# A change to a kernel

A Trainium2 kernel in raw Bass. Each change is traced through the code before it is run; then its result is given, and at the end why.

## The inputs

From the reference program:

~~~python
D_MODEL = 1024
BATCH = 1
SEQ = 256
DEPTH = 1
PLE_DIM = 256
D_POOL = 512
POOL_WINDOWS = (2, 4, 8, 16)
N_POOL_GROUPS = len(POOL_WINDOWS)
POOL_GROUP = D_POOL // N_POOL_GROUPS
D_ATTN = D_MODEL - D_POOL
N_HEADS = 8
HEAD_DIM = D_ATTN // N_HEADS
MOBA_BLOCK = 256
MOBA_TOPK = 3
Q_CHUNK = 32
NUM_BUCKETS = 32
MAX_DISTANCE = 128
D_FF = 2816
CONV_WIDTH = 3
EPS = 1e-6
D_IN = D_POOL + 3 * D_ATTN
DEPTH_2 = 2
N_MEM = 256
N_MIXERS = 3
HEAD_DIM_2 = 64
MIX_HEADS = 12
MIX_WIDTH = MIX_HEADS * HEAD_DIM_2
XA_HEADS = 4
XA_WIDTH = XA_HEADS * HEAD_DIM_2
OUT_IN = MIX_WIDTH + XA_WIDTH
ROPE_THETA = 500000.0
ROT_DIM = HEAD_DIM_2 // 4
LN_EPS = 1e-5
RMS_EPS = 1e-6
DEEPNORM_ALPHA = (2.0 * DEPTH_2) ** 0.25
DEEPNORM_BETA = (8.0 * DEPTH_2) ** -0.25
NSA_KV_HEADS = 4
NSA_GROUP = MIX_HEADS // NSA_KV_HEADS
NSA_KV_WIDTH = NSA_KV_HEADS * HEAD_DIM_2
CMP_LEN = 32
CMP_STRIDE = 16
CMP_HIDDEN = 128
SEL_BLOCK = 64
SEL_TOPK = 16
WINDOW = 512
NSA_QBLOCK = 32
MLA_Q_RANK = 256
def setup_inputs(seed=0):
    out = dict(first_inputs(seed))
    for name, value in second_inputs(seed + 1).items():
        if name != "x":
            out[name + "_2"] = value
    return out
def setup_inputs(seed=0):
    import zlib
    import numpy as np
    out = dict(_drawn_inputs(seed))
    spreads = {}
    factors = {'conv_b': 3.584,
     'nsa_cmp_pe_2': 6.227,
     'mla_q_norm_2': 8.0,
     'mla_kv_norm_2': 8.0,
     'moe_b_grp_2': 6.314,
     'moe_b_exp_2': 8.0}
    for name, (base, spread) in spreads.items():
        noise = np.random.default_rng([zlib.crc32(name.encode()), seed]).standard_normal(out[name].shape)
        drawn = base * np.exp(spread * noise) if base else spread * noise
        out[name] = __import__('jax').numpy.asarray(drawn.astype(out[name].dtype))
    for name, factor in factors.items():
        out[name] = (out[name] * factor).astype(out[name].dtype)
    return out
~~~

## The kernel

This version passes the check below. Parts that the changes do not touch are left out, as marked.

~~~python
from contextlib import ExitStack
import numpy as np
import concourse.bass as bass
from concourse import mybir
F32 = mybir.dt.float32
F32R = mybir.dt.float32r
I32 = mybir.dt.int32
ALU = mybir.AluOpType
ACT = mybir.ActivationFunctionType
AX = mybir.AxisListType
T, D = 256, 1024
KC = 8
# ... lines 13 to 16 left out
CAP = 64
# ... lines 18 to 28 left out
def constants():
# ... lines 30 to 56 left out
    return np.ascontiguousarray(np.concatenate(
        [ident, causal, np.ascontiguousarray(cok).reshape(128, 30), row,
         (p < np.arange(128)[None, :]).astype(np.float32), np.ones((128, 128), np.float32),
         np.broadcast_to(np.arange(CAP, dtype=np.float32) - 1000.0, (128, CAP)),
         np.concatenate([np.eye(CAP)] * 2)], axis=1), np.float32), onehot
C_ID, C_MASK, C_COK, C_INV, C_CNT, C_RANK, C_UP, C_ONE, C_IOTA = 0, 128, 384, 414, 438, 502, 506, 634, 762
C_TWO = C_IOTA + CAP
C_ALL = C_TWO + CAP
# ... lines 65 to 72 left out
        self.psum, self.full_sem, self.evac_sem = psum, full, evac
# ... lines 74 to 120 left out
def build(nc, ins, out, const, onehot, scratch):
    ctx = ExitStack()
    with ctx:
# ... lines 124 to 160 left out
        psum = [ctx.enter_context(nc.psum_tensor(f"ps{i}", [128, 512], F32)) for i in range(8)]
# ... lines 162 to 170 left out
        with ExitStack() as same:
            hTr, yTr = (same.enter_context(nc.sbuf_tensor(n, [128, KC, T], F32R)) for n in ("hTr", "yTr"))
# ... lines 173 to 255 left out
        y_parts = [yTr[:, 4 * i:4 * i + 4, :].rearrange("p c t -> p (c t)") for i in range(2)]
# ... lines 257 to 264 left out
        turned, middle = ring[:, 0:512], ring[:, 512:1024]
# ... lines 266 to 317 left out
        slot_gate = sm(8)
# ... lines 319 to 397 left out
        def half_number(kind, p, ee, ab):
            return 4 * BLOCKS.index((kind, p)) + 2 * ab + ee
        def half_source(i, n):
            (kind, p), ab, ee = BLOCKS[n // 4], n // 2 % 2, n % 2
            w = ins[{"g": "moe_w_gate_2", "u": "moe_w_up_2", "d": "moe_w_down_2"}[kind]][i, 2 * p + ee]
# ... lines 403 to 422 left out
        def half_view(i, kind, p, ee, ab):
            a = halves[i][half_number(kind, p, ee, ab) % NHALF]
            return a.rearrange("p (c n) -> p c n", n=1024 if kind == "d" and p < 7 else 512)
        def down_view(i, p, ee, f, hf):
            if p == 7:
                return half_view(i, "d", p, ee, hf)[:, f, :]
            return half_view(i, "d", p, ee, f // 2)[:, f % 2, hf * 512:hf * 512 + 512]
# ... lines 430 to 540 left out
                j.update(J=count, q0=tiles[-1], todo=[(q, s) for q, sp in enumerate(j["S"]) for s in range(sp[2] // 128)])
                tiles.append(tiles[-1] + len(j["S"]))
# ... lines 543 to 551 left out
        def sync_program(e):
# ... lines 553 to 614 left out
            e.wait_ge(*B.full("h2b", 1))
            e.dma_start(pin, ins["p"][0, 0].rearrange("(t p) d -> p t d", p=128)).then_inc(s_p, 16)
            for i in range(2):
                for w, name in enumerate(("ln_g_2", "ln_b_2")):
                    e.dma_start(lncols[:, i, w, :].rearrange("p (j c) -> p j c", c=NEAR),
                                ins[name][i, 0].rearrange("(j p c) -> p j c", p=128, c=NEAR)).then_inc(s_ln, 16)
            for name in names[names.index("up3"):names.index("oa1") + 1]:
                load(name)
            def expert_half(i, n):
                src = half_source(i, n)
                dst = halves[i][n % NHALF]
                if len(src.shape) == 3:
                    dst = dst.rearrange("p (j n) -> p j n", j=src.shape[1])
                e.dma_start(dst, src).then_inc(s_wh[n % NHALF], 16)
            def expert_loads(i, held, after):
                s = s_m[i]
                for n in range(NHALF):
                    if i == 0 and n == 1:
                        e.wait_ge(*B.full("qt", 2))
                    elif i == 0 and n == 2:
                        e.wait_ge(*consumed(held[0]))
                    elif i == 0 and n == 4:
                        e.wait_ge(*B.full("pt", 5))
                    elif i == 0 and n == 9:
                        e.wait_ge(*consumed(held[1]))
                    elif i == 1 and n in (1, 3):
                        e.wait_ge(*consumed(held[n // 2]))
                    elif i == 1 and n == 5:
                        e.wait_ge(*B.full("mt5", 1))
                    if n == 5:
                        e.wait_ge(s_pv, (40, 72)[i])
                    elif n == 8:
                        e.wait_ge(s_pv, (48, 80)[i])
                    elif n == 11:
                        e.wait_ge(*consumed(held[2]))
                    elif n == 13:
                        e.wait_ge(s_pc, 2 * units[name_of[held[2]]]["pieces"][1])
                    elif n == 18:
                        e.wait_ge(*B.full(f"lg{i}1", 0))
                    expert_half(i, n)
# ... lines 655 to 661 stand in the diff
                    expert_half(i, n)
                if after:
                    e.wait_ge(s["wf"], last_use(11, 12))
                    load(after[2], False)
                    e.wait_ge(s["wf"], last_use(2, 3))
                    load(after[0], False)
                    e.wait_ge(s["wf"], last_use(9, 10))
                    load(after[1], False)
                e.br(f"rest{i}_sp")
                nc.switch_bb(f"rest{i}_sp", before[i])
            expert_loads(0, ("n5", "oa0", "oa1"), ("m0", "m1", "ob0"))
            for name in ("uq", "ukv", "ob1"):
                load(name)
            expert_loads(1, ("uq", "ukv", "ob1"), ())
            e.wait_ge(s_x[0], 7)
            e.dma_start(out[0, 0:128, :], x[:, 0, :]).then_inc(s_out, 16)
            for hf in range(2):
                e.wait_ge(s_x[1], 7 + hf)
                e.dma_start(out[0, 128:256, hf * 512:hf * 512 + 512], x[:, 1, hf * 512:hf * 512 + 512]).then_inc(s_out, 16)
            e.wait_ge(s_out, 48)
            e.br("end_sp")
            for i in range(2):
                nc.switch_bb(f"many{i}_sp", before[i])
                s, after = s_m[i], (("m0", "m1", "ob0"), ())[i]
                for n in range(NHALF, 96):
                    kind, p = BLOCKS[(n - NHALF) // 4]
                    if kind == "d":
                        e.wait_ge(s["dn"], 2 * p + 2)
                    else:
                        e.wait_ge(s["uf"], 8 * p + 8)
                    expert_half(i, n)
                if after:
                    e.wait_ge(s["dn"], 16)
                    for name in after:
                        load(name, False)
                e.br(f"rest{i}_sp")
            nc.switch_bb("end_sp", before[1])
        def tensor_program(e):
            before = {}
            def claim(stage, i):
# ... lines 702 to 1030 left out
                for q in range(4):
                    h, t = 2 * c + q // 2, q % 2
                    ins_ = e.transpose(bk[0:NCMP, q * 128:q * 128 + 128], pc3[t][:, h, :], ident)
                ins_.then_inc(B.sem_full("pt", c))
            await_empty("ks", "kw", "xq", "xh", "cc1")
            attention(1)
            await_empty("o1")
            out_proj("oa", (yTr, hTr), first_piece("oa0"))
            def experts(i):
                s = s_m[i]
                e.wait_ge(B.evac_sem[4], settled[f"moe{i}"][4])
                for t, hf in ((0, 0), (0, 1), (1, 0), (1, 1)):
                    if t and hf:
                        keep_on(psum[4], 1)
                    e.wait_ge(*B.empty(("oa", "ob")[i], 2 * hf + t))
                    bk = claim(f"xr{i}{t}", hf)
                    for q in range(NEAR):
                        ins_ = e.transpose(bk[:, q * 128:q * 128 + 128], z[:, t, 512 * hf + q:512 * hf + 512:NEAR], ident)
                    ins_.then_inc(B.sem_full(f"xr{i}{t}", hf))
                for t in range(2):
                    bk = claim(f"lg{i}{t}", 0)
                    for hf in range(2):
                        e.wait_ge(*B.empty(f"xr{i}{t}", hf))
                        for k in range(4 * hf, 4 * hf + 4):
                            ins_ = e.matmul(bk[:, 0:20], xT[:, k, t * 128:t * 128 + 128], wge[:, i, k, :],
                                            start=(k == 0), stop=(k == KC - 1))
                    ins_.then_inc(B.sem_full(f"lg{i}{t}", 0))
                bk = claim(f"ct{i}", 0)
                keep_on(psum[4], 4)
                e.wait_ge(s_sel, i + 1)
                up, one = cst[:, C_UP:C_UP + 128], cst[:, C_ONE:C_ONE + 128]
                for col, m, l, t, first, last in ((0, 128, up, 0, True, True), (16, 128, one, 0, True, False),
                                                  (16, 128, up, 1, False, True), (32, 1, one[:, 0:1], 0, True, False),
                                                  (32, 1, one[:, 0:1], 1, False, True)):
                    ins_ = e.matmul(bk[0:m, col:col + 16], l, pick[:, t, :, :].rearrange("p g j -> p (g j)"),
                                    start=first, stop=last)
                ins_.then_inc(B.sem_full(f"ct{i}", 0))
                keep_on(psum[4], 3)
                for b, d in enumerate(settled[f"moe{i}"]):
                    e.wait_ge(B.evac_sem[b], d)
# ... lines 1071 to 1077 stand in the diff
                e.sem_inc(s_join, 1)
                e.br(f"rest{i}_pe")
                nc.switch_bb(f"rest{i}_pe", before[i])
            def few_tokens(i, s):
                def gather(m, hf):
                    if m == 0:
                        e.wait_ge(s_pos, i + 1)
                        e.wait_ge(s_xh, 4 * i + 2 * hf + 2)
                    elif hf == 0:
                        e.wait_ge(s["pl"], m)
                        e.wait_ge(s["y0"], 2 * (2 * m - 1))
                        e.wait_ge(s["y1"], 2 * (2 * m - 1))
                    else:
                        e.wait_ge(s["xa"], 2 * m + 1)
                        e.wait_ge(s["xb"], 2 * m + 1)
                    for part in (x_hi, x_lo):
                        if m == 0 and part is x_lo:
                            e.wait_ge(s_xl, 4 * i + 2 * hf + 2)
                        for b in range(2):
                            for c in range(2):
                                for t in range(2):
                                    ins_ = e.matmul(gathered(m, hf, b)[:, c * 256:c * 256 + 256],
                                                    x_block(t, 4 * hf + 2 * b + c, part), one_hots[:, t, :],
                                                    start=(part is x_hi and c == 0 and t == 0),
                                                    stop=(part is x_lo and c == 1 and t == 1), skip_group_check=True)
                            if part is x_lo:
                                ins_.then_inc(s["ga"])
                def project(kind, p, bank):
                    if kind == "g" and p:
                        e.wait_ge(s["bb"], p)
                        e.wait_ge(s["gv"], 2 * p)
                    for ab in range(2):
                        e.wait_ge(s["xa"], 2 * (p // 2) + ab + 1)
                        e.wait_ge(s["xb"], 2 * (p // 2) + ab + 1)
                        for ee in range(2):
                            e.wait_ge(*half_loaded(i, half_number(kind, p, ee, ab)))
                        for c in range(4):
                            for ee in range(2):
                                k = 4 * ab + c
                                o = p % 2 * 128 + ee * 64
                                ins_ = e.matmul(bank[64 * ee:64 * ee + 64, :], xg[:, k, o:o + 64],
                                                half_view(i, kind, p, ee, ab)[:, c, :], start=(k == 0), stop=(k == 7))
                        ins_.then_inc(s["wf"])
                def slots_of(p):
                    e.wait_ge(s["sl"], p + 1)
                    e.wait_ge(s_gate, i + 1)
                    table = [one_hots[:, t, p % 2 * 128:p % 2 * 128 + 128].bitcast(F32) for t in range(2)]
                    for t in range(2):
                        e.transpose(psum[0][:, t * 128:t * 128 + 128], table[t], ident)
                    for t in range(2):
                        ins_ = e.matmul(psum[0][:, 256:258], table[t], gate[:, t, 2 * p:2 * p + 2],
                                        start=(t == 0), stop=(t == 1))
                    ins_.then_inc(s["wb"])
                def down(p):
                    e.wait_ge(s["ht"], p + 1)
                    e.wait_ge(s["xa"], 2 * min(4, (p + 1) // 2 + 1))
                    e.wait_ge(s["xb"], 2 * min(4, (p + 1) // 2 + 1))
                    for part in range(2):
                        for ee in range(2):
                            e.wait_ge(*half_loaded(i, half_number("d", p, ee, part)))
                        if p < 7:
                            blocks = [(f, hf, 0, 512) for f in (2 * part, 2 * part + 1) for hf in range(2)]
                        else:
                            blocks = [(f, part, c, w) for c, w in last_columns(part) for f in range(4)]
# ... lines 1142 to 1148 stand in the diff
                        ins_.then_inc(s["wf"])
                def last_scatter():
                    e.wait_ge(s["bb"], 8)
                    done = 14
                    for hf in range(2):
                        for c, w in last_columns(hf):
                            done += 1
                            e.wait_ge(s["y0"], done)
                            e.wait_ge(s["y1"], done)
                            for t in range(2):
# ... lines 1159 to 1165 stand in the diff
                    for hf in range(2):
                        e.wait_ge(s["y0"], 2 * p + hf + 1)
                        e.wait_ge(s["y1"], 2 * p + hf + 1)
                        for t in range(2):
                            for part in range(2):
                                ins_ = e.matmul(psum[4 + 2 * t + hf][:, :], hots[:, p % 2, t * 128:t * 128 + 128],
                                                y_parts[part][:, hf * 512:hf * 512 + 512], start=(p == 0 and part == 0),
                                                stop=(p == 7 and part == 1))
                        ins_.then_inc(s["sc"])
                gather(0, 0)
                gather(0, 1)
                keep_on(psum[1], 2)
                for p in range(8):
                    if p:
                        e.wait_ge(s["sl"], p)
                    project("g", p, psum[0])
                    if p:
                        down(p - 1)
                        slots_of(p)
                        e.wait_ge(s["ht"], p)
                    project("u", p, psum[1])
                    if p == 0:
                        slots_of(p)
                    if p in (1, 3, 5):
                        gather(p // 2 + 1, 0)
                    if p:
                        scatter(p - 1)
                    if p in (1, 3, 5):
                        gather(p // 2 + 1, 1)
                    e.wait_ge(s["hm"], p + 1)
                    for f in range(4):
                        ins_ = e.transpose(psum[1][:, f * 128:f * 128 + 128], middle[:, hidden_rows(p, f)], ident)
                    ins_.then_inc(s["tf"])
                down(7)
                last_scatter()
            def many_tokens(i, s):
                for b in range(4):
                    e.wait_ge(s["yx"], b % 2 + 1)
                    for q in range(4):
                        ins_ = e.transpose(psum[4 + b][:, q * 128:q * 128 + 128],
                                           x[:, b % 2, b // 2 * 512 + q:b // 2 * 512 + 512:NEAR], ident)
# ... lines 1207 to 1224 left out
                for ex in range(16):
                    p, ee = ex // 2, ex % 2
                    for kind in "gu":
                        for ab in range(2):
                            e.wait_ge(*half_loaded(i, half_number(kind, p, ee, ab)))
# ... lines 1230 to 1235 left out
                    for f in range(4):
# ... lines 1237 to 1240 left out
                        for gv in range(2):
                            for c in range(KC):
                                wv = half_view(i, "gu"[gv], p, ee, c // 4)
# ... lines 1244 to 1321 left out
            for i in range(2):
                nc.switch_bb(f"many{i}_pe", before[i])
# ... lines 1324 to 1327 left out
                e.br(f"rest{i}_pe")
            nc.switch_bb("end_pe", before[1])
        def vector_program(e):
# ... lines 1331 to 1713 left out
                e.wait_ge(s_xh, 4 * i + 2 * j + t + 1)
                e.scalar_tensor_tensor(as_rows(x_lo[:, t, :])[:, :, m], by_rows(half), rstd[:, t:t + 1],
                                       as_rows(x_hi[:, t, :])[:, :, m].bitcast(F32), ALU.mult,
                                       ALU.subtract).then_inc(s_xl)
            def experts(i):
                s = s_m[i]
                oh4 = ohg.unsqueeze(3).broadcast_to([128, 2, 4, 4])
                for t in range(2):
                    e.wait_ge(*B.full(f"lg{i}{t}", 0))
                    e.scalar_tensor_tensor(scores[:, 5 * t:5 * t + 5, 3:7],
                                           B.ap(f"lg{i}{t}", 0)[:, 0:20].rearrange("p (g j) -> p g j", j=4), rstd[:, t:t + 1],
                                           shift[:, t, :].rearrange("p (g j) -> p g j", j=4), ALU.mult,
                                           ALU.add).then_inc(B.sem_empty(f"lg{i}{t}", 0))
                for t in range(2):
                    e.wait_ge(*B.empty(f"lg{i}{t}", 0))
                score = scores[:, :, 3:7]
                own.step(e.tensor_tensor(beaten[:, :, :, 0:3], rivals(0), score.unsqueeze(3).broadcast_to([128, 10, 4, 3]),
                                         ALU.is_ge))
                own.step(e.tensor_tensor(beaten[:, :, :, 3:6], rivals(4), score.unsqueeze(3).broadcast_to([128, 10, 4, 3]),
                                         ALU.is_gt))
                settle()
                own.step(e.tensor_reduce(tmp_all[:, 240:280], beaten.rearrange("p g j d -> p (g j) d"), AX.X, ALU.add))
                settle()
                own.step(e.tensor_scalar(ohg, place[:, :, 0, :], 1.0, None, ALU.is_lt))
                settle()
                e.scalar_tensor_tensor(pick, place[:, :, 1:5, :], 2.0, oh4, ALU.is_lt, ALU.mult).then_inc(s_sel)
                low_part(i, 0, 0)
                b = B.ap(f"ct{i}", 0)
                e.wait_ge(*B.full(f"ct{i}", 0))
                own.step(e.tensor_reduce(most, b[0:1, 32:48], AX.X, ALU.max))
                settle()
                e.tensor_copy(most_i, most).then_inc(s_most)
                e.scalar_tensor_tensor(pos, pick.rearrange("p t g j -> p (t g j)"), -1000.0, b[:, 0:32],
                                       ALU.mult, ALU.add).then_inc(B.sem_empty(f"ct{i}", 0))
                e.wait_ge(*B.empty(f"ct{i}", 0))
                places(0).then_inc(s_pos)
                low_part(i, 0, 1)
                for t in range(2):
                    low_part(i, 1, t)
                e.wait_ge(s_most, i + 1)
# ... lines 1754 to 1760 stand in the diff
                e.drain()
                e.sem_inc(s_join, 1)
                e.br(f"rest{i}_dve")
                nc.switch_bb(f"rest{i}_dve", before[i])
            iota = cst[:, C_IOTA:C_IOTA + CAP]
            def places(m):
                return e.tensor_tensor(one_hots[:, :, :].rearrange("p t (e s) -> p t e s", e=4),
                                       iota.unsqueeze(1).unsqueeze(1).broadcast_to([128, 2, 4, CAP]),
                                       pos.rearrange("p (t e) -> p t e", t=2)[:, :, 4 * m:4 * m + 4].unsqueeze(3)
                                       .broadcast_to([128, 2, 4, CAP]), ALU.is_equal)
            def gates(i):
                own.step(e.tensor_reduce(gmax, scores[:, :, 3:7], AX.X, ALU.max))
                settle()
                e.tensor_tensor(soft, scores[:, :, 3:7], gmax.unsqueeze(2).broadcast_to([128, 10, 4]), ALU.subtract).then_inc(s_gx)
                e.wait_ge(s_sel, i + 1)
                e.wait_ge(s_gw, i + 1)
                weights = soft.rearrange("p (t g) j -> p t g j", t=2)
                own.step(e.tensor_reduce(gs, weights[:, :, 0, :], AX.X, ALU.add))
                own.step(e.tensor_tensor(gate.rearrange("p t (g j) -> p t g j", g=4), weights[:, :, 1:5, :], pick, ALU.mult))
                settle()
                own.step(e.tensor_reduce(m1, gate, AX.X, ALU.add))
                settle()
                own.step(e.tensor_tensor(m1, m1, gs, ALU.mult))
                settle()
                own.step(e.reciprocal(m2, m1))
                settle()
                e.tensor_tensor(gate, gate, m2.unsqueeze(2).broadcast_to([128, 2, 16]), ALU.mult).then_inc(s_gate)
            def residual(i, scale):
                e.wait_ge(s_r, 32 * (i + 1))
                for t in range(2):
                    if scale:
                        ins_ = e.scalar_tensor_tensor(x[:, t, :], x[:, t, :], rstd[:, t:t + 1], z[:, 0, :], ALU.mult, ALU.mult)
                    else:
                        ins_ = e.tensor_tensor(x[:, t, :], x[:, t, :], z[:, 0, :], ALU.mult)
                    own.step(ins_)
                settle()
                for t in range(2):
                    own.step(e.tensor_tensor(x[:, t, :], x[:, t, :], z[:, 1, :], ALU.add))
                settle()
            def finish_experts(i, full):
                for t, hf in ((0, 0), (1, 0), (0, 1)):
                    add_stats(f"mo{i}", 2 * t + hf, t, hf, full(hf))
                rooted = variance(0)
                add_stats(f"mo{i}", 3, 1, 1, full(1))
                rooted = rooted, variance(1)
                for t in range(2):
                    layer_norm(t, 3 + i, rooted[t])
            def few_tokens(i, s):
                def keep_slots(p):
                    e.wait_ge(s["wb"], p + 1)
                    if p >= 2:
                        e.wait_ge(s["sc"], 2 * (p - 2) + 2)
                    e.tensor_copy(hots[:, p % 2, :], psum[0][:, 0:256]).then_inc(s["bb"])
                    for ee in range(2):
                        e.tensor_copy(slot_gate[64 * ee:64 * ee + 64, p:p + 1],
                                      psum[0][64 * ee:64 * ee + 64, 256 + ee:257 + ee]).then_inc(s["gv"])
                def keep(m, hf):
                    e.wait_ge(s["ga"], 4 * m + 2 * hf + 2)
                    if m:
                        e.wait_ge(s["wf"], block_done("u", 2 * m - 1))
                    for c in range(2):
                        k = 4 * hf + 2 + c
                        ins_ = e.tensor_scalar(xg[:, k, :], gathered(m, hf, 1)[:, c * 256:c * 256 + 256], lncols[:, i, 0, k:k + 1],
                                               lncols[:, i, 1, k:k + 1], ALU.mult, ALU.add)
                    ins_.then_inc(s["xb"])
                def keep_down(p):
                    e.wait_ge(s["gv"], 2 * p + 2)
                    for hf in range(2):
                        part = slice(hf * 512, hf * 512 + 512)
                        e.wait_ge(s["y0"], 2 * p + hf + 1)
                        e.scalar_tensor_tensor(y_parts[1][:, part], psum[2 + hf][:, :], slot_gate[:, p:p + 1],
                                               y_parts[0][:, part].bitcast(F32), ALU.mult,
                                               ALU.subtract).then_inc(s["y1"])
                def last_down():
                    e.wait_ge(s["gv"], 16)
                    done = 14
                    for hf in range(2):
                        for c, w in last_columns(hf):
# ... lines 1839 to 1845 stand in the diff
                keep(0, 1)
                gates(i)
                for p in range(8):
                    if p:
                        keep_slots(p)
                        if p in (1, 3, 5):
                            e.wait_ge(s["ga"], 4 * (p // 2) + 4)
                            places(p // 2 + 1).then_inc(s["pl"])
                        keep_down(p - 1)
                    e.wait_ge(s["sl"], p + 1)
                    e.wait_ge(s["wf"], block_done("u", p))
                    e.tensor_tensor(middle, middle, psum[1][:, :], ALU.mult).then_inc(s["hm"])
                    if p == 0:
                        keep_slots(0)
                    if p in (1, 3, 5):
                        for hf in range(2):
                            keep(p // 2 + 1, hf)
                    if p == 6:
                        residual(i, True)
                last_down()
            def many_tokens(i, s):
                gates(i)
                for t in range(2):
                    e.tensor_scalar(x[:, t, :], x[:, t, :], rstd[:, t:t + 1], None, ALU.mult).then_inc(s["yx"])
                for b in range(4):
                    e.wait_ge(s["xa"], b + 1)
                    for q in range(4):
                        k = b // 2 * 4 + q
                        ins_ = e.tensor_scalar(xT_all[:, k, b % 2 * 128:b % 2 * 128 + 128], psum[4 + b][:, q * 128:q * 128 + 128],
                                               lncols[:, i, 0, k:k + 1], lncols[:, i, 1, k:k + 1], ALU.mult, ALU.add)
                    ins_.then_inc(s["xb"])
                e.wait_ge(s["gh"], 1)
                e.tensor_copy(gT[0:16, :], psum[0][0:16, 0:256]).then_inc(s["mo"])
                for n in range(64):
                    e.wait_ge(s["ua"], n + 1)
                    tm = tms[n % 3]
                    e.tensor_tensor(tm, tm, psum[1 + n % 3][:, 256:512], ALU.mult).then_inc(s["uv"])
                e.wait_ge(s["yx"], 2)
                residual(i, False)
            experts(0)
# ... lines 1886 to 1944 left out
            for i in range(2):
                nc.switch_bb(f"many{i}_dve", before[i])
# ... lines 1947 to 1953 left out
                e.br(f"rest{i}_dve")
            nc.switch_bb("end_dve", before[1])
        def scalar_program(e):
# ... lines 1957 to 1960 left out
            def evac(stage, i, dst, src, scale=None, full=None):
# ... lines 1962 to 1964 left out
                else:
                    e.mul(dst, src, scale).then_inc(B.sem_empty(stage, i))
            def high(stage, i, dst, src, scale=None, full=None):
# ... lines 1968 to 1970 left out
                else:
                    e.mul(dst, src, scale).then_inc(s_hi)
# ... lines 1973 to 2143 left out
            keys("ks", ksT)
            cast(p0 + 6, p0 + 7)
            hidden(0)
            cast(p0 + 7, p0 + 8)
            first_row(6, 4, 420, p0 + 3)
            hidden(1)
            for i in (0, 2):
                evac("qt", i, qT2[:, 2 * i:2 * i + 2, :], B.ap("qt", i)[:, :].rearrange("p (c t) -> p c t", c=2), -0.125)
            for kv in range(2):
                evac(f"cc{kv}", 0, kcm[kv][0:NCMP, :, :], B.ap(f"cc{kv}", 0)[0:NCMP, 0:256].rearrange("p (h d) -> p h d", h=4))
            for i in (6, 7):
                e.wait_ge(*B.empty("n", i))
            e.activation(sgt, pjB[:, :, 2304 - PJ_B:2340 - PJ_B], ACT.Sigmoid).then_inc(s_sgt)
            p0 = first_piece("n3")
            cast(p0 + 4, p0 + 7)
            first_row(8, 3, 512, p0 + 3)
            for t in range(2):
                e.wait_ge(s_csx, t + 1)
                e.activation(pc3[t], pc3[t], ACT.Exp).then_inc(s_cse)
            evac("xh", 0, xqT[:, 1, :], B.ap("xh", 0)[:, 0:256], -0.125, used(first_piece("n5"), 1))
            keys("kw", kwT)
            evac("xq", 0, xqT[:, 0, :], B.ap("xq", 0)[:, 0:256], -0.125)
            for c in (0, 2, 4):
                evac("pt", c, PcT2[c][0:NCMP, :, :], B.ap("pt", c)[0:NCMP, :].rearrange("p (h t) -> p h t", h=2))
            attention(1, 0)
            p0 = first_piece("oa0")
            cast(p0 + 2, p0 + 8)
            def experts(i):
                s = s_m[i]
                for t in range(2):
                    for c in range(2):
                        evac(f"xr{i}{t}", c, xT[:, 4 * c:4 * c + 4, t * 128:t * 128 + 128],
                             B.ap(f"xr{i}{t}", c)[:, :].rearrange("p (c t) -> p c t", c=4))
                for j in range(2):
                    for t in range(2):
                        m, half = slice(128 * j, 128 * j + 128), x[:, t, 512 * j:512 * j + 512]
                        if j == 0:
                            e.wait_ge(s_x[t], 4 + 2 * i)
                            e.wait_ge(s_rstd, 9 + 6 * i + t)
                        e.mul(as_rows(x_hi[:, t, :])[:, :, m], by_rows(half), rstd[:, t:t + 1]).then_inc(s_xh)
# ... lines 2184 to 2190 stand in the diff
                e.sem_inc(s_join, 1)
                e.br(f"rest{i}_act")
                nc.switch_bb(f"rest{i}_act", before[i])
            def few_tokens(i, s):
                def keep(m, hf):
                    e.wait_ge(s["ga"], 4 * m + 2 * hf + 1)
                    if m:
                        e.wait_ge(s["wf"], block_done("u", 2 * m - 1))
                    for c in range(2):
                        k = 4 * hf + c
                        ins_ = e.activation(xg[:, k, :], gathered(m, hf, 0)[:, c * 256:c * 256 + 256], ACT.Identity,
                                            bias=lncols[:, i, 1, k:k + 1], scale=lncols[:, i, 0, k:k + 1])
                    ins_.then_inc(s["xa"])
                def keep_down(p):
                    e.wait_ge(s["gv"], 2 * p + 2)
                    for hf in range(2):
                        e.wait_ge(s["wf"], block_done("d", p))
                        if p:
                            e.wait_ge(s["sc"], 2 * (p - 1) + hf + 1)
                        e.mul(y_parts[0][:, hf * 512:hf * 512 + 512], psum[2 + hf][:, :],
                              slot_gate[:, p:p + 1]).then_inc(s["y0"])
                def last_down():
                    e.wait_ge(s["gv"], 16)
                    for hf in range(2):
                        for c, w in last_columns(hf):
                            if hf and c == 0:
                                e.wait_ge(s["mo"], 1)
# ... lines 2218 to 2224 stand in the diff
                exponentials(i)
                for p in range(8):
                    e.wait_ge(s["wf"], block_done("g", p))
                    if p:
                        e.wait_ge(s["tf"], p)
                    e.activation(middle, psum[0][:, :], ACT.Silu).then_inc(s["sl"])
                    if p:
                        keep_down(p - 1)
                    if p in (1, 3, 5):
                        for hf in range(2):
                            keep(p // 2 + 1, hf)
                    e.wait_ge(s["tf"], p + 1)
                    if p:
                        e.wait_ge(s["wf"], block_done("d", p - 1))
                    e.copy(turned, psum[1][:, :]).then_inc(s["ht"])
                last_down()
            def exponentials(i):
                e.wait_ge(s_gx, i + 1)
                e.activation(soft, soft, ACT.Exp).then_inc(s_gw)
            def many_tokens(i, s):
                exponentials(i)
                for ex in range(16):
                    e.wait_ge(s["gh"], ex + 2)
                    if ex >= 2:
                        e.wait_ge(s["pl"], 4 * ex - 4)
                    e.copy(gbcs[ex % 2], psum[0][:, 0:256]).then_inc(s["y0"])
                    for f in range(4):
                        n = 4 * ex + f
                        e.wait_ge(s["uf"], n + 1)
                        if n >= 3:
                            e.wait_ge(s["pl"], n - 2)
                        e.activation(tms[n % 3], psum[1 + n % 3][:, 0:256], ACT.Silu).then_inc(s["ua"])
            experts(0)
            p0 = first_piece("m0")
            cast(p0, p0 + 2)
            for t in range(2):
                turned_high("x4", 2 * t, t, hTr)
            cast(p0 + 2, p0 + 4)
            cast(p0 + 4, p0 + 7)
            evac("m", 0, pm[:, 0, 0:416], B.ap("m", 0)[:, 0:416], None, used(p0 + 3, 0))
# ... lines 2265 to 2307 left out
            for i in range(2):
                nc.switch_bb(f"many{i}_act", before[i])
# ... lines 2310 to 2313 left out
                e.br(f"rest{i}_act")
            nc.switch_bb("end_act", before[1])
        def pool_program(e):
# ... lines 2317 to 2366 left out
                inverse_root(rstd[:, 2 + t:3 + t])
                inverse_root(rstd[:, t:t + 1])
            e.wait_ge(s_z, 4)
            gain(1, ins["g_ffn_post"][0])
            for j in range(NJ):
                e.wait_ge(s_h2h, j + 1)
                e.drain()
                e.tensor_tensor(h2l[:, j, :], gbs[j % 3], h2h[:, j, :].bitcast(F32), ALU.subtract).then_inc(s_h2)
            for t in range(2):
                inverse_root(rstd[:, 2 + t:3 + t])
            def norm_gains(i):
                for w, name in enumerate(("ln_g_2", "ln_b_2")):
                    e.dma_start(z[:, w, :], ins[name][i, 0].partition_broadcast(128)).then_inc(s_r, 16)
                gain(0, ins["ln_g_2"][i, 1])
                gain(1, ins["ln_b_2"][i, 1])
            e.wait_ge(s_x[1], 2)
            e.wait_ge(*B.empty("pe", 0))
            for kv in range(2):
                X = kvX[kv]
                e.drain()
                e.memset(X[:, 4, :], 0.0)
                e.drain()
                e.tensor_copy(X[:, 4, 0:32:2], peT[:, kv * 16:kv * 16 + 16]).then_inc(s_kcz)
                e.drain()
                e.memset(X[64:128, 0:4, T - 1:T], 0.0).then_inc(s_kcz)
            e.drain()
            e.memset(kcB, 0.0).then_inc(s_kcz)
            e.drain()
            e.memset(hs, 0.0).then_inc(s_kcz)
            for t in range(2):
                e.wait_ge(s_x[t], 3)
            for a in (0, 320):
                e.drain()
                e.memset(kcp[:, a:a + 64], 0.0).then_inc(s_kcz)
            attention(1)
            for t in range(2):
                inverse_root(rstd[:, t:t + 1])
            def experts(i):
                s = s_m[i]
                e.wait_ge(s_most, i + 1)
# ... lines 2407 to 2413 stand in the diff
                for t in range(2):
                    inverse_root(rstd[:, t:t + 1])
                e.drain()
                e.sem_inc(s_join, 1)
                e.br(f"rest{i}_pool")
                nc.switch_bb(f"rest{i}_pool", before[i])
            experts(0)
            p0 = first_piece("m0")
            phi, plo = (a[:, 0:piece[p0][2]] for a in pieces[p0 % 4])
            e.wait_ge(s_cast, p0 + 1)
            e.drain()
            e.tensor_tensor(plo, slot_of("m0")[:, 0:piece[p0][2]], phi.bitcast(F32), ALU.subtract).then_inc(s_cut)
            for n in range(2):
                inverse_root(rsm[:, n, :])
            e.wait_ge(s_mrope, 2)
            e.wait_ge(*used(first_piece("m1") + 3, 1))
            for part in range(3):
                for t in range(2):
                    if part == 2:
                        e.wait_ge(*B.full("mt1", 1))
                    e.drain()
                    e.tensor_copy(qks[1][part % 2][:, t, :, 64:96],
                                  pm[:, t, 384:416].unsqueeze(1).broadcast_to([128, 4, 32])).then_inc(s_kp)
            attention(2)
            for t in range(2):
                inverse_root(rstd[:, t:t + 1])
            experts(1)
            e.br("end_pool")
            for i in range(2):
                nc.switch_bb(f"many{i}_pool", before[i])
                s = s_m[i]
                root.n = at_branch[i]
                for n64 in range(64):
                    ex, f = n64 // 4, n64 % 4
                    e.wait_ge(s["uv"], n64 + 1)
                    e.wait_ge(s["y0"], ex + 1)
                    if ex >= 2:
                        e.wait_ge(s["dn"], ex - 1)
                    e.drain()
                    e.tensor_tensor(yes[ex % 2][:, f * 256:f * 256 + 256], tms[n64 % 3], gbcs[ex % 2],
# ... lines 2454 to 2460 left out
                e.br(f"rest{i}_pool")
# ... lines 2462 to 2502 left out
~~~

## The check

Each version is built for the chip and then run in the instruction-level simulator with its race detector on. The run must end, and the outputs must be finite and agree with the reference within bounds. A version can fail by a data race, a semaphore race, a deadlock, NaN or inf, wrong values, a read of memory that it has not written, or a refusal by the build. The simulator fills memory that was never written with NaN and refuses most reads of bytes that still belong to an earlier tile. The race detector takes semaphore waits and drains, with what follows from them, as order. Queue order serves between TensorE's matmuls and transposes, except in the row-tile case below; on another engine it does not order a compute instruction's write after an earlier compute instruction's read, whatever the distance. It also counts as data races, when nothing orders them, two engines on one PSUM bank and 32-partition quadrant, reads included; two matmuls from different row tiles of one tiling mode into one bank and quadrant; and two Pool instructions in which different Q7 cores both read or both write the same 16 partitions, the cores being counted from each operand's start partition. A wait on an engine's compute instruction covers its earlier compute instructions. Most reads of SBUF or PSUM bytes last written under another tensor's name are refused, padding included.

## Change 1, to the kernel above

~~~diff
--- before.py
+++ after.py
@@ -655,7 +655,7 @@
                 e.wait_ge(s_most, i + 1)
                 n = e.value_load(most_i, min_val=0, max_val=T)
                 before[i] = nc.cur_bb
-                e.br_cond(n <= 1, f"few{i}_sp", f"many{i}_sp")
+                e.br_cond(n <= CAP, f"few{i}_sp", f"many{i}_sp")
                 nc.switch_bb(f"few{i}_sp", before[i])
                 for n in range(NHALF, 96):
                     e.wait_ge(s["wf"], half_done(n - NHALF))
@@ -1071,7 +1071,7 @@
                 e.wait_ge(s_most, i + 1)
                 n = e.value_load(most_i, min_val=0, max_val=T)
                 before[i] = nc.cur_bb
-                e.br_cond(n <= 1, f"few{i}_pe", f"many{i}_pe")
+                e.br_cond(n <= CAP, f"few{i}_pe", f"many{i}_pe")
                 nc.switch_bb(f"few{i}_pe", before[i])
                 few_tokens(i, s)
                 e.drain()
@@ -1142,7 +1142,7 @@
                         for f, hf, c, w in blocks:
                             for ee in range(2):
                                 o = f * 128 + ee * 64
-                                ins_ = e.matmul(psum[2 + hf][64 * ee:64 * ee + 64, c:c + w], turned[:, o:o + 64],
+                                ins_ = e.matmul((psum[0] if c else psum[2 + hf])[64 * ee:64 * ee + 64, c:c + w], turned[:, o:o + 64],
                                                 down_view(i, p, ee, f, hf)[:, c:c + w], start=(f == 0), stop=(f == 3))
                             if p == 7 and f == 3 and c + w < 512:
                                 ins_.then_inc(s["mo"])
@@ -1159,7 +1159,7 @@
                                 for part in range(2):
                                     ins_ = e.matmul(psum[4 + 2 * t + hf][:, c:c + w], hots[:, 1, t * 128:t * 128 + 128],
                                                     y_parts[part][:, hf * 512 + c:hf * 512 + c + w], start=False,
-                                                    stop=(part == 1))
+                                                    stop=(part == 1 and c + w == 512))
                             ins_.then_inc(s["sc"])
                 def scatter(p):
                     e.wait_ge(s["bb"], p + 1)
@@ -1754,7 +1754,7 @@
                 n = e.value_load(most_i, min_val=0, max_val=T)
                 at_branch[i] = own.n, root.n
                 before[i] = nc.cur_bb
-                e.br_cond(n <= 1, f"few{i}_dve", f"many{i}_dve")
+                e.br_cond(n <= CAP, f"few{i}_dve", f"many{i}_dve")
                 nc.switch_bb(f"few{i}_dve", before[i])
                 few_tokens(i, s)
                 finish_experts(i, lambda hf: (s["sc"], 15 + 2 * hf))
@@ -1839,7 +1839,8 @@
                             done += 1
                             part = slice(hf * 512 + c, hf * 512 + c + w)
                             e.wait_ge(s["y0"], done)
-                            e.scalar_tensor_tensor(y_parts[1][:, part], psum[2 + hf][:, c:c + w], slot_gate[:, 7:8],
+                            e.scalar_tensor_tensor(y_parts[1][:, part], (psum[0] if c else psum[2 + hf])[:, c:c + w],
+                                                   slot_gate[:, 7:8],
                                                    y_parts[0][:, part].bitcast(F32), ALU.mult,
                                                    ALU.subtract).then_inc(s["y1"])
                 keep(0, 0)
@@ -2184,7 +2185,7 @@
                 e.wait_ge(s_most, i + 1)
                 n = e.value_load(most_i, min_val=0, max_val=T)
                 before[i] = nc.cur_bb
-                e.br_cond(n <= 1, f"few{i}_act", f"many{i}_act")
+                e.br_cond(n <= CAP, f"few{i}_act", f"many{i}_act")
                 nc.switch_bb(f"few{i}_act", before[i])
                 few_tokens(i, s)
                 e.drain()
@@ -2218,7 +2219,7 @@
                             else:
                                 e.wait_ge(s["wf"], block_done("d", 7) - (hf == 0))
                             e.wait_ge(s["sc"], 12 + hf + 1)
-                            e.mul(y_parts[0][:, hf * 512 + c:hf * 512 + c + w], psum[2 + hf][:, c:c + w],
+                            e.mul(y_parts[0][:, hf * 512 + c:hf * 512 + c + w], (psum[0] if c else psum[2 + hf])[:, c:c + w],
                                   slot_gate[:, 7:8]).then_inc(s["y0"])
                 keep(0, 0)
                 keep(0, 1)
@@ -2407,7 +2408,7 @@
                 n = e.value_load(most_i, min_val=0, max_val=T)
                 at_branch[i] = root.n
                 before[i] = nc.cur_bb
-                e.br_cond(n <= 1, f"few{i}_pool", f"many{i}_pool")
+                e.br_cond(n <= CAP, f"few{i}_pool", f"many{i}_pool")
                 nc.switch_bb(f"few{i}_pool", before[i])
                 e.wait_ge(s["ga"], 16)
                 norm_gains(i)
~~~

### Trace

1. Hunks in order.
- Sync, Tensor, Vector, Scalar and Pool branches: `n <= 1` becomes `n <= CAP` (64). The `few` path replaces `many` whenever the fullest expert holds at most 64 tokens.
- Tensor `down`: blocks with `c` nonzero write `psum[0][64*ee:64*ee+64, c:c+w]` instead of `psum[2+hf]`. For p<7, c is always 0, so only p=7 is touched.
- `last_scatter`: `stop` is set only for the piece ending at column 512.
- Vector `last_down` and Scalar `last_down`: for c nonzero both read `psum[0][:, c:c+w]`.

2. Which path runs? 256 tokens pick 2 experts each, so 512 assignments fall on 16 experts, 32 on average. `most` is the maximum of `b[0:1, 32:48]`, so it is at least 32. With `n <= 1` the passing version always ran `many`. With CAP, `few` runs unless one expert exceeds 64, twice the mean. The bias factors (8.0 on `moe_b_exp_2`, 6.314 on `moe_b_grp_2`) skew the routing, and their base scale is not printed. `few` is likely in at least one layer but not certain.

3. Shape of `last_columns`. Its definition is left out; the semaphore counts constrain it. `scatter(p)` for p=0..6 gives `s["sc"]` 14 increments. `finish_experts` waits for `15 + 2*hf`, that is 15 and 17, so `last_scatter` adds one piece for hf=0 and two for hf=1. This agrees with Scalar: `if hf and c == 0` waits `s["mo"] >= 1`, which is raised when `c + w < 512`. The pieces are A=(hf0, 0, 512), B=(hf1, 0, w) and C=(hf1, w, 512−w), with `done` = 15, 16, 17.

4. What does the bank move address? Before the change, C was written into `psum[3]` while Scalar could already read B from `psum[3]` after `mo`, which is one bank with two engines. After the change C lands in bank 0, and the B read of bank 3 no longer meets it. Who else uses bank 0 near C?

5. Earlier users of `psum[0]`.
- `project("g", 7)` writes it. Scalar's Silu reads it and raises `sl` to 8.
- `slots_of(7)` waits `sl >= 8`, then writes columns 0:258 and raises `wb` to 8.
- Vector `keep_slots(7)` waits `wb >= 8`. It reads `psum[0][:, 0:256]` (`bb`=8), then two `slot_gate` copies (`gv`=15, 16).
- Then Vector computes `middle * psum[1]` and raises `hm` to 8. Tensor waits `s["hm"] >= 8` before the transposes of p=7, and `down(7)` comes after those.
A wait on a Vector instruction covers its earlier ones, so the `keep_slots(7)` reads precede C's matmuls. The write-after-read is closed by `e.wait_ge(s["hm"], p + 1)`.

6. C's accumulation groups. ee=0 writes partitions 0–63 and ee=1 writes 64–127, each with `start=(f == 0)`. The Trainium skill, PSUM — Partial Sum Buffer, says a first matmul clears bits per bank and written quadrants, so these two groups in different quadrants are independent. Both operands start at partition 0, so there is one row tile. Values in C are complete after f=3.

7. Readers of C. Scalar waits `wf >= block_done("d", 7)`, the final increment of part 1, attached to C's last matmul. It then waits `sc >= 14`, multiplies, and raises `y0` to 17. Vector waits `y0 >= 17` before its `psum[0]` read. Scalar and Vector are therefore ordered on bank 0, and both come after the writes.

8. Readers of B. Scalar waits `mo >= 1` (B's last matmul) and raises `y0` to 16. Vector waits for 16 and reads bank 3. Meanwhile Scalar's C read is on bank 0 rather than bank 3, so the Scalar-against-Vector overlap on bank 3 also goes. For A, Scalar waits `block_done − 1`, the end of part 0, and reads bank 2 while Tensor writes banks 3 and 0. No shared bank.

9. Do `down(7)`'s writes to banks 2 and 3 wait for `keep_down(6)`? Tensor's `scatter(6)` waits `y0` and `y1 >= 13, 14`, and it is issued in trip 7 before `down(7)`. Those values are exactly the `keep_down(6)` reads. For a middle trip, `down(3)` in trip 4 follows `scatter(2)` in trip 3, which waited `y1 >= 6`. Closed.

10. `last_scatter` against `finish_experts`. Piece A writes banks 4 and 6 (`sc`=15). B and C write banks 5 and 7 (`sc`=16, 17). Vector reads hf=0 results after 15 and hf=1 results after 17. `add_stats` is left out; under the mapping `psum[4 + 2*t + hf]` the early reads touch banks 4 and 6 only. With the new flag, each of banks 5 and 7 gets one `stop`, on C's part 1, and banks 4 and 6 get it on A. The same page says the last flag has no effect on hardware. `start=False` accumulates onto bits set by `scatter(0)`.

11. The newly live steady loop, banks 0 and 1.
- Trip 0: Silu reads bank 0 after `wf` for g0. `slots_of(0)` waits `sl >= 1`. `project("g", 1)` waits `bb >= 1` and `gv >= 2`.
- Trip 3: `project("g", 3)` waits `gv >= 6`, and `slots_of(3)` waits `sl >= 4`.
- Bank 1: `project("u", p)` follows `ht >= p`, the Scalar copy to `turned`. The transposes wait `hm`.
- `middle`: Silu waits `tf >= p`, the transposes that read it.
- `turned`: the copy waits for `down(p−1)` through `wf`.
Each pair has its wait.

12. Other live buffers.
- `y_parts[0]`: Scalar waits `sc >= 2(p−1)+hf+1`. That scatter waited `y1`, which covers Vector's read of it.
- `y_parts[1]`: Vector waits `y0`, which follows the same `sc`.
- `hots[:, p%2]`: waits `sc >= 2(p−2)+2`.
- `one_hots`: `places` at p=1 follows `keep_slots(1)` (`wb >= 2`, covering `slots_of(0)` and `slots_of(1)`) and `ga >= 4`. At p=5 it waits `ga >= 12`.
- `xg`: both `keep` functions wait `block_done("u", 2m−1)`.

13. Gather banks. `gathered` is left out. For m ≥ 1 the printed waits fit banks 2 and 3: `y0`, `y1 >= 2(2m−1)`. For m=1 that is 2, which is `keep_down(0)`. `down(p)` waits `xa` and `xb`: p=1 needs 4 (keeps of m=1), and p=6 needs `2*min(4, 4)` = 8, the total. Scalar reads b=0 after `ga` odd, and Vector reads b=1 after `ga` even. The counts are reachable: Vector's `keep(1, ·)` sits in trip 1, before Tensor's `down(1)` in trip 2. No wait cycle appears.

14. Empty slots. One-hot columns of unused slots are zero, so `xg` holds the finite bias there. `slot_gate` is 0 and the `hots` rows are 0. No NaN arises from the printed lines.

15. Weighing. No printed access in the changed lines lacks an order. The riskiest new access is C's write into `psum[0]` against Vector's `keep_slots(7)` reads, closed by `e.wait_ge(s["hm"], p + 1)` at p=7. Its reads are closed by `block_done("d", 7)` and `y0 >= 17`. The residual risk lies in the `few` path, through the unprinted `gathered`, `add_stats`, `half_done` and Pool lines, where a data race would be the likeliest fault. The forecast is a pass.

Verdict before the run: it passes the check (chance of passing: 66 in 100).

### Result

The version passed the check. It also gave the right result on a Trainium2 chip.

## Why change 1 passed

A near version failed with a data race:

~~~text
PsumBankConflict: PSUM bank conflict (core 0): Activation READ(ps3) and the earlier PE WRITE(ps3) both use PSUM bank 3, partitions 0-31, and nothing orders them: the earlier instruction is PE instruction #3541 and engine Activation is only synchronized with PE instructions through #3534.
Prior Instruction I-5342 :  PE Matmult out=[dt.float32@ps3_set+256:[[512, 64], [1, 256]]] in=[dt.float32@ring_set+4864:[[5120, 128], [1, 256]], dt.float32@ring_set+384:[[5120, 128], [1, 64]]] start_tensor_calc=False stop_tensor_calc=True tile_size=(128, 64) tile_position=(0, 0) 
[cut]
~~~

From that version to this one:

~~~diff
--- before.py
+++ after.py
@@ -1143,5 +1143,5 @@
                             for ee in range(2):
                                 o = f * 128 + ee * 64
-                                ins_ = e.matmul(psum[2 + hf][64 * ee:64 * ee + 64, c:c + w], turned[:, o:o + 64],
+                                ins_ = e.matmul((psum[0] if c else psum[2 + hf])[64 * ee:64 * ee + 64, c:c + w], turned[:, o:o + 64],
                                                 down_view(i, p, ee, f, hf)[:, c:c + w], start=(f == 0), stop=(f == 3))
                             if p == 7 and f == 3 and c + w < 512:
@@ -1840,5 +1840,6 @@
                             part = slice(hf * 512 + c, hf * 512 + c + w)
                             e.wait_ge(s["y0"], done)
-                            e.scalar_tensor_tensor(y_parts[1][:, part], psum[2 + hf][:, c:c + w], slot_gate[:, 7:8],
+                            e.scalar_tensor_tensor(y_parts[1][:, part], (psum[0] if c else psum[2 + hf])[:, c:c + w],
+                                                   slot_gate[:, 7:8],
                                                    y_parts[0][:, part].bitcast(F32), ALU.mult,
                                                    ALU.subtract).then_inc(s["y1"])
@@ -2219,5 +2220,5 @@
                                 e.wait_ge(s["wf"], block_done("d", 7) - (hf == 0))
                             e.wait_ge(s["sc"], 12 + hf + 1)
-                            e.mul(y_parts[0][:, hf * 512 + c:hf * 512 + c + w], psum[2 + hf][:, c:c + w],
+                            e.mul(y_parts[0][:, hf * 512 + c:hf * 512 + c + w], (psum[0] if c else psum[2 + hf])[:, c:c + w],
                                   slot_gate[:, 7:8]).then_inc(s["y0"])
                 keep(0, 0)
~~~

The weakest place is the last down projection, p=7, hf=1. Its columns come in two pieces, and the only wait that holds Scalar's read of the first behind these matmuls is `e.wait_ge(s["mo"], 1)`, raised when the first piece's last matmul completes, while Tensor goes on with the second piece. The rule is in the Trainium skill, PSUM — Partial Sum Buffer: two engines on one bank and 32-partition quadrant collide even at disjoint columns. The check counts it as a race.

In the near version both pieces target `psum[2 + hf]`, bank 3. The message names I-5342, a matmul into `ps3_set+256`, 256 columns on 64 partitions, with the stop flag set: the second piece, f=3, ee=0. Activation is synchronized only through #3534; 3541 − 3534 = 7, the position of f=3, ee=0 among that piece's eight matmuls. The Activation read is likely the first-piece `e.mul` in `last_down`. The passing kernel held the same lines, likely shielded by `n <= 1`, which sent every layer to `many`.

`(psum[0] if c else psum[2 + hf])` moves the second piece to bank 0, and both readers follow it. Vector's earlier bank 0 reads in `keep_slots(7)` are ordered by `e.wait_ge(s["hm"], p + 1)`; Scalar's new read waits `block_done("d", 7)`, Vector's waits `y0` at 17.

The trace in hindsight. The forecast was right. Step 4 decided it: it named the bank 3 overlap that the message reports, and steps 5 and 7 closed the new bank 0 accesses. Step 3 inferred the three pieces from semaphore counts, `last_columns` being left out; the message confirms a second piece of 256 columns starting at 256. Step 2's doubt about the branch is settled: the near version met its conflict inside `down`, so `few` runs in at least one layer. Steps 10 and 13 rested on the unprinted `add_stats` and `gathered`, and steps 7, 8 and 12 on the unprinted `block_done`; the pass settles these for this input only.

To carry over. When a matmul output is split into column pieces so that another engine can read the first piece early, check that the later piece is written to a different PSUM bank or quadrant, and that the bank it moves to has its earlier readers covered by a wait. When a branch threshold changes, trace the newly live path as new code.
